# A change to a kernel

A Trainium2 kernel in Tile. Each change is traced through the code before it is run; then its result is given, and at the end why.

## The inputs

From the reference program:

~~~python
D_MODEL = 1024
BATCH = 1
SEQ = 256
DEPTH = 2
N_MEM = 256
HEAD_DIM = 64
N_MEM_HEADS = 4
MEM_WIDTH = N_MEM_HEADS * HEAD_DIM
CONV_WIDTH = D_MODEL - MEM_WIDTH
CONV_K = 3
N_Q_HEADS = CONV_WIDTH // HEAD_DIM
N_KV_HEADS = 4
GROUP = N_Q_HEADS // N_KV_HEADS
Q_WIDTH = N_Q_HEADS * HEAD_DIM
KV_WIDTH = N_KV_HEADS * HEAD_DIM
A_PROJ = 3 * CONV_WIDTH + MEM_WIDTH
B_PROJ = Q_WIDTH + MEM_WIDTH
WINDOW = 128
BLOCK = 128
REL_BUCKETS = 32
REL_MAX_DIST = 128
D_FF = ((8 * D_MODEL + 3 * 256 - 1) // (3 * 256)) * 256
N_A = DEPTH // 2
N_B = DEPTH - N_A
EPS = 1e-5
N_MIXERS = 2
N_ML_LAYERS = (DEPTH + 1) // 2
N_NSA_LAYERS = DEPTH // 2
RMS_EPS = 1e-6
LN_EPS = 1e-6
NEG_INF = -1e30
ML_INNER = 2 * D_MODEL
ML_HEADS = 4
ML_DH = ML_INNER // ML_HEADS
ML_CONV = 4
ML_QKV_BLK = 4
ML_NBLK = ML_INNER // ML_QKV_BLK
ML_CHUNK = 64
NSA_HEADS = 16
NSA_GROUPS = 4
NSA_HPG = NSA_HEADS // NSA_GROUPS
NSA_DK = 64
NSA_DV = 64
NSA_INNER = NSA_HEADS * NSA_DV
ROPE_DIM = NSA_DK // 4
def setup_inputs(seed=0):
    out = dict(first_inputs(seed))
    for name, value in second_inputs(seed + 1).items():
        if name != "x":
            out[name + "_2"] = value
    return out
def setup_inputs(seed=0):
    import zlib
    import numpy as np
    out = dict(_drawn_inputs(seed))
    spreads = {}
    factors = {'kv_norm': 3.934,
     'b_sinks': 6.75,
     'mem_norm': 7.967,
     'ml_conv_b_2': 3.077,
     'ml_ln_w_2': 5.395,
     'ml_skip_2': 8.0,
     'nsa_norm_2': 8.0,
     'nsa_b_gate_2': 8.0,
     'nsa_cmp_pe_2': 4.659,
     'final_norm_2': 2.957}
    for name, (base, spread) in spreads.items():
        noise = np.random.default_rng([zlib.crc32(name.encode()), seed]).standard_normal(out[name].shape)
        drawn = base * np.exp(spread * noise) if base else spread * noise
        out[name] = __import__('jax').numpy.asarray(drawn.astype(out[name].dtype))
    for name, factor in factors.items():
        out[name] = (out[name] * factor).astype(out[name].dtype)
    return out
~~~

## The kernel

This version passes the check below. Parts that the changes do not touch are left out, as marked.

~~~python
from contextlib import ExitStack
import numpy as np
import concourse.bass as bass
import concourse.tile as tile
from concourse import mybir
from concourse.masks import make_identity
from concourse._compat import with_exitstack
F32 = mybir.dt.float32
F32R = mybir.dt.float32r
AF = mybir.ActivationFunctionType
OP = mybir.AluOpType
AX = mybir.AxisListType
P = 128
S = 256
D = 1024
# ... lines 16 to 24 stand in the diff
    return out
def _phase_b(name, layer, nk, rows=None):
    rows = np.arange(nk * P) if rows is None else rows
    out = []
    for h in range(2):
        for i in range(nk // 2):
# ... lines 31 to 36 stand in the diff
    c = _blocks("a_w_in", 0, np.arange(1536, 2304))
    q = _blocks("a_w_in", 0, np.arange(2304, 2560))
# ... lines 39 to 54 left out
def _swa_blocks():
    k = _blocks("w_kv", None, np.arange(256))
    q = _blocks("b_w_q", 0, np.arange(768))
    m = _blocks("b_w_q", 0, np.arange(768, 1024))
# ... lines 59 to 67 stand in the diff
    return (3584 + 3 * h + b).reshape(-1)
def _nsa_blocks():
    def f(a, n):
        return _blocks("nsa_w_in_2", 0, np.arange(a, a + n))
    q, kc, vc = f(0, 1024), f(1024, 256), f(1280, 256)
    ks, kw, z = f(1536, 256), f(2048, 256), f(2560, 1024)
    gate = [("nsa_w_in_2", 0, _nsa_gate_cols())]
    first = kc + vc + ks + kw + gate
# ... lines 76 to 81 left out
def stream():
# ... lines 83 to 89 left out
    first, kk, rest = _swa_blocks()
    out += _phase_a(first[0])
    out += [("blk", b, 0) for b in kk[0]]
# ... lines 93 to 108 stand in the diff
    ws = np.zeros((len(specs), P, 1024), np.float32)
    def mat(name, layer):
        a = inputs[name]
        return a if layer is None else a[layer]
    for t, (kind, what, i) in enumerate(specs):
        if kind == "grp":
            v = ws[t].reshape(P, 2, 4, P)
            for b, (name, layer, cols) in enumerate(what):
                w = mat(name, layer)[256 * i:256 * i + 256][:, cols]
                v[:, :, b, :len(cols)] = w.reshape(2, P, len(cols)).transpose(1, 0, 2)
        elif kind == "blk":
            name, layer, cols = what
# ... lines 121 to 126 stand in the diff
            w = mat(name, layer)[rows][:, cols]
            v[:, :, :len(cols)] = w.reshape(2, P, len(cols)).transpose(1, 0, 2)
        else:
            v = ws[t].reshape(P, 2, 2, 256)
            w = inputs[what][:, 256 * i:256 * i + 256, 256:512]
            v[...] = w.reshape(2, 2, P, 256).transpose(2, 1, 0, 3)
    return ws
_SM = {}
# ... lines 135 to 141 stand in the diff
NSM = _n
def lay_small(inputs):
    sm = np.zeros((P, NSM), np.float32)
    def put(name, a):
        o, w = _SM[name]
        a = a.reshape(a.shape[0], -1)
        sm[:a.shape[0], o:o + w] = a
    def feat(v):
        return v.reshape(-1, P).T
    put("mem_norm", feat(inputs["mem_norm"]))
    for l in range(2):
        put("mix%d" % l, feat(inputs["norm_mix"][l]))
        put("ffn%d" % l, feat(inputs["norm_ffn"][l]))
    put("kvn", feat(inputs["kv_norm"]))
    put("fin", feat(inputs["final_norm"]))
# ... lines 157 to 167 stand in the diff
    wif = inputs["ml_w_if_2"][0].reshape(3, 4, P, 4, 8)
    put("wif", wif.transpose(2, 0, 1, 3, 4))
    put("sinks", np.broadcast_to(inputs["b_sinks"][0], (P, 12)))
# ... lines 171 to 201 left out
def kernel_body(ctx, tc, ws, xn, xT0, memn, memT0, small, band, rope, gfin, gfin2,
# ... lines 203 to 207 left out
    def dbg(name, ap):
        if dump is not None and name in dump:
            nc.sync.dma_start(dump[name], ap)
# ... lines 211 to 219 stand in the diff
    def acc(name="acc"):
        return bank("acc", name, 4)
    def trb(name="trb"):
        return bank("tr", name, 2)
    def att(name="att"):
        return bank("att", name, 2)
    def chunk(name, dt=F32):
        return cp.tile([P, 260], dt, tag="c", name=name)[:, :S]
    def col(name, w=1):
        return sm.tile([P, w], F32, tag="s%d" % w, name=name)
    def load_w():
        t = cur[0]
        cur[0] += 1
        raw = wp.tile([P, 1024], F32, tag="raw", name="raw")
        nc.sync.dma_start(raw, ws[t])
        hi = wp.tile([P, 1024], F32R, tag="hi", name="hi")
        lo = wp.tile([P, 1024], F32R, tag="lo", name="lo")
        nc.scalar.activation(hi, raw, AF.Copy)
        nc.vector.tensor_tensor(lo, raw, hi, op=OP.subtract)
        return specs[t][0], hi, lo
    smt = const.tile([P, NSM], F32, name="smt")
    def sv(name, i=0, n=1, rows=P):
        o = _SM[name][0]
        return smt[:rows, o + i:o + i + n]
# ... lines 244 to 247 left out
    ident = const.tile([P, P], F32, name="ident")
    make_identity(nc, ident)
    def split(src, name, gain=None):
        hi = chunk(name + "h", F32R)
        lo = chunk(name + "l", F32R)
# ... lines 253 to 260 left out
        hi = big.tile([P, 8, S], F32R, tag="xth", name="xth", bufs=2)
        lo = big.tile([P, 8, S], F32R, tag="xtl", name="xtl", bufs=2)
# ... lines 263 to 270 left out
    def transpose_x(src, tt, half, todo):
        pt = trb("xtp")
        for c in range(4):
            kc = 4 * half + c
            nc.tensor.transpose(pt[:, c * P:(c + 1) * P], src[:, kc * P:(kc + 1) * P], ident)
        for pair, gain in todo:
            for c in range(4):
                kc = 4 * half + c
                split_into(pair[0][:, kc, tt * P:(tt + 1) * P], pair[1][:, kc, tt * P:(tt + 1) * P],
                           pt[:, c * P:(c + 1) * P], gain[:, kc:kc + 1])
    def sumsq(src, half, ss, scale=1.0):
# ... lines 282 to 284 left out
    def rsq(ss, eps):
        v = col("var")
        nc.vector.tensor_tensor(v, ss[:, 0:1], ss[:, 1:2], op=OP.add)
        nc.vector.tensor_scalar(v, v, 1.0 / D, eps, op0=OP.mult, op1=OP.add)
        s = col("std")
# ... lines 290 to 295 stand in the diff
        for tt in range(2):
            nc.tensor.transpose(pt[:, tt * P:(tt + 1) * P], cols2[tt].to_broadcast([P, P]), ident)
        rb = wk.tile([P, S], F32, tag="rb", name="rb", bufs=2)
        nc.scalar.activation(rb, pt[:, :S], AF.Copy)
        rb8 = None
        if scale8:
            rb8 = wk.tile([P, S], F32, tag="rb8", name="rb8", bufs=2)
            nc.scalar.activation(rb8, pt[:, :S], AF.Copy, scale=0.125)
        return rb, rb8
    def mm3(o, lh, ll, rh, rl, start, stop):
# ... lines 306 to 311 stand in the diff
            kind, hi, lo = load_w()
            assert kind == "grp"
            for k2 in range(2):
                kc = 2 * i + k2
# ... lines 316 to 322 left out
    def proj_blk(pair, kinds, evac):
        for kd in kinds:
            kind, hi, lo = load_w()
            assert kind == "blk"
            a = acc()
            for kc in range(8):
# ... lines 329 to 334 stand in the diff
        for i in range(ntile):
            tiles.append(load_w())
        def one(i, tt):
            _, hi, lo = tiles[i]
            for k2 in range(2):
                kc = 2 * i + k2
                lh, ll = lhs(kc)
                o = k2 * 512
                s = slice(tt * P, tt * P + P)
                nc.tensor.matmul(accs[tt][:, :n], lh[:, s], hi[:, o:o + n], start=kc == 0, stop=False)
                nc.tensor.matmul(accs[tt][:, :n], lh[:, s], lo[:, o:o + n], start=False, stop=False)
                nc.tensor.matmul(accs[tt][:, :n], ll[:, s], hi[:, o:o + n], start=False,
                                 stop=kc == 2 * ntile - 1)
# ... lines 348 to 353 stand in the diff
            evac(tt, accs[tt][:, :n])
    x = [big.tile([P, D], F32, tag="x%d" % tt, name="x%d" % tt) for tt in range(2)]
    def residual(lhs, ntile, after):
        for h in range(2):
            def ev(tt, p, h=h):
                xs = x[tt][:, 512 * h:512 * h + 512]
# ... lines 360 to 365 stand in the diff
            self.pair = xt_pair()
            self.todo = [(self.pair, gain)]
            if gain2 is not None:
# ... lines 369 to 391 left out
    for kc in range(8):
# ... lines 393 to 395 left out
    for tt in range(2):
# ... lines 397 to 401 left out
    mrb, _ = bcast_row(mr)
# ... lines 403 to 406 left out
        for hh in range(2):
# ... lines 408 to 412 left out
    accs = [acc() for _ in range(4)]
    for i in range(4):
        _, hi, lo = load_w()
# ... lines 416 to 429 left out
    for tt in range(2):
# ... lines 431 to 434 left out
    for kc in range(8):
        split_into(nm0.pair[0][:, kc], nm0.pair[1][:, kc], xti[:, kc], sv("mix0", kc))
    for tt in range(2):
# ... lines 438 to 441 left out
    def softmax_tail(pr, sums, extra=None):
        rs = col("rs", 2)
# ... lines 444 to 455 stand in the diff
            for hh in range(2):
# ... lines 457 to 471 stand in the diff
            lg = pl.rearrange("p (h k) -> p h k", h=2)
            nc.vector.tensor_reduce(mx, lg, axis=AX.X, op=OP.max, negate=True)
            for hh in range(2):
# ... lines 475 to 481 stand in the diff
                v = MV[kb, l][:, (2 * b + hh) * 64:(2 * b + hh) * 64 + 64]
                nc.tensor.matmul(po[64 * hh:64 * hh + 64, :S], v, pts[kb][:, hh], start=kb == 0, stop=kb == 1)
        yT[6 + b] = split(po[:, :S], "ym")
    yT = [None] * 8
    tmp = {}
    def ev_a(kd, p):
        k, i = kd
# ... lines 489 to 495 stand in the diff
            nc.gpsimd.tensor_tensor(c, c, nm0.rb, op=OP.mult)
            tmp["c"] = c
        elif k == "u":
# ... lines 499 to 501 left out
            w = [sv("aconv", tap * 6 + i) for tap in range(3)]
            nc.scalar.activation(cv, v, AF.Copy, scale=w[2])
            nc.vector.scalar_tensor_tensor(cv[:, 1:], v[:, :S - 1], w[1], cv[:, 1:], op0=OP.mult, op1=OP.add)
# ... lines 505 to 517 stand in the diff
            k, i = kd
            t = chunk("ff")
            nc.vector.tensor_tensor(t, p, nm.rb, op=OP.mult)
# ... lines 521 to 529 left out
    nm = Norm(sv("ffn0", 0, 8), 1e-5)
# ... lines 531 to 540 left out
    y1 = [None] * 8
    def ev_b(kd, p):
# ... lines 543 to 550 left out
                nc.vector.tensor_tensor(KO[g][64:128], p[s], nm1.rb[s], op=OP.mult)
            return
# ... lines 553 to 579 stand in the diff
            for hh in range(2):
                h = 2 * i + hh
                nc.vector.tensor_tensor_reduce(pr[hh], lg[:, hh], bandt[h][:, S - n:], -1.0,
                                               nsink[:, h:h + 1], OP.add, OP.min, mx[:, hh:hh + 1])
                nc.scalar.activation(pr[hh], pr[hh], AF.Exp, scale=-1.0, bias=mx[:, hh:hh + 1],
                                     accum_out=sums[:, hh:hh + 1])
            es = col("es", 2)
            nc.vector.tensor_tensor(es, mx, sv("sinks", 2 * i, 2), op=OP.add)
# ... lines 588 to 601 stand in the diff
        b = chunk("band")
        nc.sync.dma_start(b, band[:, h])
        bandt.append(b)
    gft = big.tile([P, D], F32, tag="gf", name="gft", bufs=1)
    nc.sync.dma_start(gft, gfin.to_broadcast([P, D]))
    first, kk, rest = _swa_blocks()
    proj_a(nm1.pair, first[1], ev_b)
    proj_blk(nm1.pair2, kk[1], ev_b)
    def ev_v(tt, p):
# ... lines 611 to 620 stand in the diff
    nml = Norm(gml, 1e-5, final=True)
    ffn(1, nm, nml)
# ... lines 623 to 649 stand in the diff
    nc.gpsimd.memset(ones4, 1.0)
    mskT = const.tile([P, S], F32, name="mskT")
    nc.gpsimd.memset(mskT, 0.0)
    nc.gpsimd.affine_select(out=mskT[:, 0:P], in_=mskT[:, 0:P], compare_op=OP.is_ge, fill=NEG, base=0,
                            pattern=[[1, P]], channel_multiplier=-1)
    mskN = const.tile([P, S], F32, name="mskN")
    nc.gpsimd.memset(mskN, 0.0)
    nc.gpsimd.affine_select(out=mskN[:, P:S], in_=mskN[:, P:S], compare_op=OP.is_ge, fill=NEG, base=0,
                            pattern=[[-1, P]], channel_multiplier=1)
    xin = [None] * 16
    xc = [None] * 16
# ... lines 661 to 695 stand in the diff
            a = chunk("xin")
            nc.vector.tensor_tensor(a, p, nml.rb, op=OP.mult)
            cv = chunk("xc")
            w = [sv("mconv", tap * 16 + c) for tap in range(4)]
            nc.scalar.activation(cv, a, AF.Copy, scale=w[3])
            for d in range(1, 4):
                nc.vector.scalar_tensor_tensor(cv[:, d:], a[:, :S - d], w[3 - d], cv[:, d:],
                                               op0=OP.mult, op1=OP.add)
# ... lines 704 to 723 stand in the diff
        rt = chunk("rt")
        nc.gpsimd.memset(rt, 0.0)
        row = [chunk("row")[0:4] for i in range(5)]
        ip, xf, e, lf, bc = row
        nc.vector.tensor_scalar(ip, pr[0:4, 0:S], sv("bi", rows=4), None, op0=OP.add)
        nc.vector.tensor_scalar(xf, pr[0:4, S:2 * S], sv("bf", rows=4), None, op0=OP.add)
        nc.vector.scalar_tensor_tensor(e, xf, -1.0, xf, op0=OP.mult, op1=OP.max)
        nc.scalar.activation(e, e, AF.Exp, scale=-1.0)
        nc.vector.tensor_scalar(e, e, 1.0, None, op0=OP.add)
        nc.scalar.activation(lf, e, AF.Ln)
        nc.vector.scalar_tensor_tensor(lf, xf, 0.0, lf, op0=OP.min, op1=OP.subtract)
        nc.vector.tensor_tensor_scan(bc, ones4, lf, 0.0, OP.mult, OP.add)
        nc.vector.tensor_tensor(rt[0:4], ip, bc, op=OP.subtract)
        nc.vector.tensor_tensor_scan(e, rt[0:4], rt[0:4], 0.0, OP.max, OP.max)
# ... lines 738 to 749 stand in the diff
                                RC[:, tt, 32 + t:33 + t].to_broadcast([P, P]), ident)
        w0 = chunk("w0")
        w1 = chunk("w1")
        nc.vector.tensor_tensor(w0, pm[:, 0:S], mskT, op=OP.add)
# ... lines 754 to 759 stand in the diff
        for c in range(4):
            nc.tensor.matmul(pq[:, S:S + P], kt[4 * t + c][:, P:S], xc[4 * t + c][:, P:S],
                             start=c == 0, stop=c == 3)
# ... lines 763 to 768 stand in the diff
            for h, n in enumerate((257, 256)):
                nc.tensor.matmul(pn[h][:, :n], w0[:, tt * P:(tt + 1) * P], vnat[0, t, h][:, :n],
# ... lines 771 to 778 left out
            rd = col("rd")
# ... lines 780 to 785 left out
            nc.vector.tensor_scalar(v, v, 1e-6, None, op0=OP.add)
            nc.scalar.activation(v, v, AF.Sqrt)
            nc.vector.reciprocal(v, v)
            nc.vector.tensor_tensor(rd, rd, v, op=OP.mult)
            nb = col("nb")
            nc.vector.tensor_scalar(nb, mv[:, 0:1], rd, -1.0, op0=OP.mult, op1=OP.mult)
            hn[tt] = wk.tile([P, 512], F32, tag="hn", name="hn", bufs=2)
# ... lines 793 to 798 stand in the diff
                for tt in range(2):
                    o = ii * S + tt * P
                    i = 2 * hp + ii
                    nc.tensor.transpose(pt[:, o:o + P], hn[tt][:, i * P:(i + 1) * P], ident)
            for ii in range(2):
                c = 4 * t + 2 * hp + ii
                y = chunk("yml")
                nc.scalar.activation(y, pt[:, ii * S:(ii + 1) * S], AF.Copy, scale=sv("mlw", c))
# ... lines 807 to 815 stand in the diff
        w1t.append([])
# ... lines 817 to 826 left out
    nc.gpsimd.affine_select(out=cmask, in_=cmask, compare_op=OP.is_ge, fill=NEG, base=-31,
                            pattern=[[P, 2], [-16, 16]], channel_multiplier=1)
    valid = const.tile([P, 1], F32, name="valid")
    nc.gpsimd.memset(valid, 1.0)
    nc.gpsimd.affine_select(out=valid, in_=valid, compare_op=OP.is_ge, fill=0.0, base=-31,
                            pattern=[[1, 1]], channel_multiplier=1)
# ... lines 833 to 838 left out
    for br in ("ks", "kw"):
# ... lines 840 to 856 left out
    yn = [None] * 8
    ptc = [None] * 4
    def rope_to(q, outs):
# ... lines 860 to 864 left out
        for o, s in outs:
            nc.vector.tensor_tensor(o, a[s], sh[s], op=OP.add)
# ... lines 867 to 891 stand in the diff
        nc.scalar.activation(KCM[0:64, :, 0], kv4, AF.Copy)
        nc.scalar.activation(KCM[64:128, :, 1], kv4, AF.Copy)
        pv = att("vcmp")
# ... lines 895 to 899 left out
        for g in range(4):
# ... lines 901 to 907 stand in the diff
                o = tt * 64 + pp * 32
                nc.tensor.matmul(pl[:, o:o + 32], qn[2 * g + pp][:, tt * P:(tt + 1) * P],
                                 KCM[:, g].rearrange("p h c -> p (h c)"), start=True, stop=True)
        sc = wk.tile([P, 2, 4, 16], F32, tag="csc", name="csc", bufs=2)
        nc.vector.tensor_tensor(sc, pl[:, 0:P].rearrange("p (t h c) -> p t h c", t=2, h=4),
                                cmask.unsqueeze(2).to_broadcast([P, 2, 4, 16]), op=OP.add)
        mx = sm.tile([P, 2, 4], F32, tag="cmx", name="cmx")
        nc.vector.tensor_reduce(mx, sc, axis=AX.X, op=OP.max)
        nc.vector.tensor_tensor(sc, sc, mx.unsqueeze(3).to_broadcast([P, 2, 4, 16]), op=OP.subtract)
        nc.scalar.activation(sc, sc, AF.Exp)
        su = sm.tile([P, 2, 4], F32, tag="csu", name="csu")
        nc.vector.tensor_reduce(su, sc, axis=AX.X, op=OP.add)
        nc.vector.reciprocal(su, su)
        nc.vector.tensor_tensor(su, su, gate[:, :, 4 * g:4 * g + 4], op=OP.mult)
# ... lines 922 to 927 stand in the diff
        ptc[g] = chunk("ptc")
# ... lines 929 to 941 stand in the diff
                for hh in range(2):
                    nc.vector.tensor_tensor_reduce(pr[hh], lg[:, hh], mskN[:, S - n:], -1.0, -NEG,
                                                   OP.add, OP.min, mx[:, hh:hh + 1])
                    nc.scalar.activation(pr[hh], pr[hh], AF.Exp, scale=-1.0, bias=mx[:, hh:hh + 1],
                                         accum_out=sums[:, hh:hh + 1])
                rs = col("rs", 2)
                nc.vector.reciprocal(rs, sums)
                h0 = 16 * (1 + b) + 2 * i
# ... lines 950 to 963 stand in the diff
        yn[i] = split(y, "yn")
    def ev_n(kd, p):
        k, i = kd
        rb = nmn.rb
        if k in ("kc", "vc"):
            for g in (2 * i, 2 * i + 1):
                s = slice(64 * (g % 2), 64 * (g % 2) + 64)
# ... lines 971 to 977 stand in the diff
            outs = []
# ... lines 979 to 982 left out
        elif k == "g":
# ... lines 984 to 986 left out
            pt = trb("gtp")
# ... lines 988 to 997 left out
        else:
            szn[i] = chunk("szn")
# ... lines 1000 to 1008 stand in the diff
        for b in range(2):
# ... lines 1010 to 1016 left out
    def last(tt, h):
        sumsq(x[tt], h, fss[tt])
        if h == 1:
            r = rsq(fss[tt], 1e-6)
            for hh in range(2):
                xs = x[tt][:, 512 * hh:512 * hh + 512]
# ... lines 1023 to 1029 stand in the diff
    def tr(a):
        return np.ascontiguousarray(a[0].T.reshape(8, P, S).transpose(1, 0, 2))
# ... lines 1032 to 1046 left out
def kernel(**inputs):
# ... lines 1048 to 1052 left out
    for name, a in lay_inputs(inputs).items():
        arrays["in_%s_dram" % name] = a
        args.append(nc.dram_tensor("in_%s_dram" % name, a.shape, mybir.dt.from_np(a.dtype),
# ... lines 1056 to 1061 left out
~~~

## The check

Each version is built for the chip and then run in the instruction-level simulator with its race detector on. The run must end, and the outputs must be finite and agree with the reference within bounds. A version can fail by a data race, a semaphore race, a deadlock, NaN or inf, wrong values, a read of memory that it has not written, or a refusal by the build. The simulator fills memory that was never written with NaN and refuses most reads of bytes that still belong to an earlier tile. Tile gives a tile its slot at its first write; tiles of one tag take their slots in the order in which the code first writes them, while other ready work may be reordered; a deadlock over slots is found when the kernel is built.

## Change 1, to the kernel above

~~~diff
--- before.py
+++ after.py
@@ -16,9 +16,6 @@
 NEG = -1.0e30
 def _blocks(name, layer, cols):
     return [(name, layer, np.asarray(cols[i:i + P])) for i in range(0, len(cols), P)]
-def _ml_perm():
-    t, j, n = np.meshgrid(np.arange(4), np.arange(4), np.arange(128), indexing="ij")
-    return (512 * t + 4 * n + j).reshape(-1)
 def _phase_a(blocks):
     out = [("grp", blocks[:4], i) for i in range(4)]
     out += [("blk", b, 0) for b in blocks[4:]]
@@ -31,6 +28,9 @@
             out.append(("row", (name, layer, rows[i * 256:(i + 1) * 256],
                                 np.arange(512 * h, 512 * h + 512)), i))
     return out
+OUT_ORDER = [6, 7, 0, 1, 2, 3, 4, 5]
+def _phase_k(name, order):
+    return [("rowk", (name, 0, k), 0) for k in order]
 def _a_in_blocks():
     u = _blocks("a_w_in", 0, np.arange(0, 768))
     b = _blocks("a_w_in", 0, np.arange(768, 1536))
@@ -59,9 +59,8 @@
     first = m + q[0:2], [("m", 0), ("m", 1), ("q", 0), ("q", 1)]
     return first, (k, [("k", 0), ("k", 1)]), (q[2:], [("q", i) for i in range(2, 6)])
 def _ml_blocks():
-    pm = _ml_perm()
-    x = _blocks("ml_w_in_2", 0, pm)
-    z = _blocks("ml_w_in_2", 0, 2048 + pm)
+    x = _blocks("ml_w_in_2", 0, np.arange(2048))
+    z = _blocks("ml_w_in_2", 0, np.arange(2048, 4096))
     return x + z, [("x", i) for i in range(16)] + [("z", i) for i in range(16)]
 def _nsa_gate_cols():
     h, b = np.meshgrid(np.arange(16), np.arange(3), indexing="xy")
@@ -93,16 +92,16 @@
     out += [("row", ("w_kv", None, np.arange(i * 256, i * 256 + 256), np.arange(256, 512)), i)
             for i in range(4)]
     out += [("blk", b, 0) for b in rest[0]]
-    out += _phase_b("b_w_out", 0, 8)
+    out += _phase_k("b_w_out", OUT_ORDER)
     out += _phase_a(_ffn_blocks(1)[0]) + _phase_b("w_down", 1, 22)
     out += _phase_a(_ml_blocks()[0])
-    out += _phase_b("ml_w_out_2", 0, 16, _ml_perm())
+    out += _phase_k("ml_w_out_2", range(16))
     first, rest = _nsa_blocks()
     out += _phase_a(first[0])
     vcols = np.concatenate([np.arange(1792, 2048), np.arange(2304, 2560)])
     out += [("row", ("nsa_w_in_2", 0, np.arange(i * 256, i * 256 + 256), vcols), i) for i in range(4)]
     out += [("blk", b, 0) for b in rest[0]]
-    out += _phase_b("nsa_w_out_2", 0, 8)
+    out += _phase_k("nsa_w_out_2", range(8))
     return out
 def lay_stream(inputs):
     specs = stream()
@@ -121,6 +120,9 @@
             v = ws[t].reshape(P, 8, P)
             w = mat(name, layer)[:, cols]
             v[:, :, :len(cols)] = w.reshape(8, P, len(cols)).transpose(1, 0, 2)
+        elif kind == "rowk":
+            name, layer, k = what
+            ws[t] = mat(name, layer)[k * P:(k + 1) * P]
         elif kind == "row":
             name, layer, rows, cols = what
             v = ws[t].reshape(P, 2, 512)
@@ -135,7 +137,7 @@
 _n = 0
 for _name, _w in (("mem_norm", 8), ("mix0", 8), ("mix1", 8), ("ffn0", 8), ("ffn1", 8), ("kvn", 8),
                   ("fin", 8), ("mln", 8), ("nsan", 8), ("aconv", 18), ("mconv", 64), ("mcb", 16),
-                  ("mlw", 16), ("mskip", 16), ("wq", 64), ("wk", 64), ("wv", 64), ("wif", 384),
+                  ("mlw", 16), ("mskip", 16), ("wq", 64), ("wk", 64), ("wv", 64), ("wvt", 64), ("wif", 384),
                   ("sinks", 12), ("bgate", 1), ("bi", 1), ("bf", 1), ("pe", 32)):
     _SM[_name] = (_n, _w)
     _n += _w
@@ -157,11 +159,12 @@
     put("mln", feat(inputs["ml_norm_2"][0]))
     put("nsan", feat(inputs["nsa_norm_2"][0]))
     put("aconv", inputs["a_conv_w"][0].reshape(3, 6, P).transpose(2, 0, 1))
-    pm = _ml_perm()
-    put("mconv", inputs["ml_conv_w_2"][0][:, pm].reshape(4, 16, P).transpose(2, 0, 1))
-    put("mcb", feat(inputs["ml_conv_b_2"][0][pm]))
-    put("mlw", feat(inputs["ml_ln_w_2"][0][pm]))
-    put("mskip", feat(inputs["ml_skip_2"][0][pm]))
+    put("mconv", inputs["ml_conv_w_2"][0].reshape(4, 16, P).transpose(2, 0, 1))
+    put("mcb", feat(inputs["ml_conv_b_2"][0]))
+    put("mlw", feat(inputs["ml_ln_w_2"][0]))
+    put("mskip", feat(inputs["ml_skip_2"][0]))
+    wv = inputs["ml_w_v_2"][0].transpose(0, 2, 1).reshape(16, P, 4)
+    put("wvt", wv.transpose(1, 0, 2))
     for name in ("q", "k", "v"):
         w = inputs["ml_w_%s_2" % name][0].reshape(4, P, 4, 4)
         put("w" + name, w.transpose(1, 0, 2, 3))
@@ -211,9 +214,10 @@
     const = ctx.enter_context(tc.tile_pool(name="const", bufs=1))
     wp = ctx.enter_context(tc.tile_pool(name="wp", bufs=4))
     big = ctx.enter_context(tc.tile_pool(name="big", bufs=1))
-    cp = ctx.enter_context(tc.tile_pool(name="cp", bufs=66))
+    cp = ctx.enter_context(tc.tile_pool(name="cp", bufs=61))
     wk = ctx.enter_context(tc.tile_pool(name="wk", bufs=2))
     sm = ctx.enter_context(tc.tile_pool(name="sm", bufs=8))
+    dr = ctx.enter_context(tc.tile_pool(name="dr", bufs=1, space=bass.MemoryType.DRAM))
     ps = ctx.enter_context(tc.tile_pool(name="ps", bufs=1, space=bass.MemoryType.PSUM))
     def bank(tag, name, bufs):
         return ps.tile([P, 512], F32, tag=tag, name=name, bufs=bufs)
@@ -290,6 +294,9 @@
         nc.scalar.activation(s, v, AF.Sqrt)
         r = col("rst")
         nc.vector.reciprocal(r, s)
+        nc.vector.tensor_scalar(v, v, r, r, op0=OP.mult, op1=OP.mult)
+        nc.vector.tensor_scalar(v, v, -0.5, 1.5, op0=OP.mult, op1=OP.add)
+        nc.vector.tensor_tensor(r, r, v, op=OP.mult)
         return r
     def bcast_row(cols2, scale8=False):
         pt = trb("rbp")
@@ -306,6 +313,16 @@
         nc.tensor.matmul(o, lh, rh, start=start, stop=False)
         nc.tensor.matmul(o, lh, rl, start=False, stop=False)
         nc.tensor.matmul(o, ll, rh, start=False, stop=stop)
+    jobs = []
+    def tick(width=3):
+        for g in list(jobs[:width]):
+            try:
+                next(g)
+            except StopIteration:
+                jobs.remove(g)
+    def drain_to(done, width=3):
+        while not done():
+            tick(width)
     def proj_a(pair, kinds, evac):
         accs = [acc() for _ in range(4)]
         for i in range(4):
@@ -329,6 +346,7 @@
                 mm3(a[:, :S], hi[:, kc * P:kc * P + P], lo[:, kc * P:kc * P + P],
                     pair[0][:, kc], pair[1][:, kc], kc == 0, kc == 7)
             evac(kd, a[:, :S])
+            tick()
     def proj_nat(lhs, n, ntile, evac, tail):
         accs = [acc() for _ in range(2)]
         tiles = []
@@ -348,6 +366,7 @@
         for i in range(ntile - tail):
             for tt in range(2):
                 one(i, tt)
+            tick()
         for tt in range(2):
             for i in range(ntile - tail, ntile):
                 one(i, tt)
@@ -360,6 +379,35 @@
                 nc.vector.tensor_tensor(xs, p, xs, op=OP.add)
                 after(tt, h)
             proj_nat(lhs, 512, ntile, ev, min(2, ntile))
+    def residual_k(lhs, order, after, tail=2, width=3):
+        accs = [[acc() for _ in range(2)] for _ in range(2)]
+        late = []
+        n = len(order)
+        for m, kc in enumerate(order):
+            drain_to(lambda: lhs[kc] is not None, width)
+            kind, hi, lo = load_w()
+            assert kind == "rowk"
+            def one(tt, h, m=m, kc=kc, hi=hi, lo=lo):
+                s = slice(tt * P, tt * P + P)
+                c = slice(512 * h, 512 * h + 512)
+                o = accs[tt][h]
+                nc.tensor.matmul(o, lhs[kc][0][:, s], hi[:, c], start=m == 0, stop=False)
+                nc.tensor.matmul(o, lhs[kc][0][:, s], lo[:, c], start=False, stop=False)
+                nc.tensor.matmul(o, lhs[kc][1][:, s], hi[:, c], start=False, stop=m == n - 1)
+            if m < n - tail:
+                for tt in range(2):
+                    for h in range(2):
+                        one(tt, h)
+                tick(width)
+            else:
+                late.append(one)
+        for h in range(2):
+            for tt in range(2):
+                for one in late:
+                    one(tt, h)
+                xs = x[tt][:, 512 * h:512 * h + 512]
+                nc.vector.tensor_tensor(xs, accs[tt][h], xs, op=OP.add)
+                after(tt, h)
     class Norm:
         def __init__(self, gain, eps, scale8=False, gain2=None, final=False):
             self.eps, self.scale8, self.final = eps, scale8, final
@@ -444,12 +492,6 @@
         nc.vector.reciprocal(rs, sums)
         for hh in range(2):
             nc.vector.tensor_scalar(pr[hh], pr[hh], rs[:, hh:hh + 1], None, op0=OP.mult)
-    def probs(tt, n, name):
-        pl = att(name)
-        mx = col("mx", 2)
-        sums = col("sums", 2)
-        pr = [chunk("pr")[:, :n] for _ in range(2)]
-        return pl, mx, sums, pr
     def spread(pr, tt, nkb, pts):
         pt = trb("ptp")
         for kb in range(nkb):
@@ -457,15 +499,23 @@
                 o = (kb * 2 + hh) * P
                 nc.tensor.transpose(pt[:, o:o + P], pr[hh][:, kb * P:(kb + 1) * P], ident)
         for kb in range(nkb):
-            nc.scalar.activation(pts[kb][:, :, tt * P:(tt + 1) * P],
-                                 pt[:, kb * 256:kb * 256 + 256].rearrange("p (h q) -> p h q", h=2),
-                                 AF.Copy)
-    def pt_tiles():
-        return [wk.tile([P, 2, S], F32, tag="mpt%d" % kb, name="pts", bufs=2) for kb in range(2)]
+            src = pt[:, kb * 256:kb * 256 + 256].rearrange("p (h q) -> p h q", h=2)
+            dst = pts[kb]
+            if dst.shape[2] == S:
+                dst = dst[:, :, tt * P:(tt + 1) * P]
+            nc.scalar.activation(dst, src, AF.Copy)
+    def wide():
+        return wk.tile([P, 2, S], F32, tag="mpt", name="pts", bufs=6)
+    def narrow():
+        return chunk("ptn").rearrange("p (h q) -> p h q", h=2)
     def mem_attention(qT, l, b, yT):
-        pts = pt_tiles()
-        for tt in range(2):
-            pl, mx, sums, pr = probs(tt, S, "mlg")
+        pts = [wide(), wide()]
+        prs = []
+        for tt in range(2):
+            pl = att("mlg")
+            mx, sums = col("mx", 2), col("sums", 2)
+            pr = [chunk("pr") for _ in range(2)]
+            prs.append(pr)
             for hh in range(2):
                 nc.tensor.matmul(pl[:, hh * S:(hh + 1) * S], qT[:, tt * P:(tt + 1) * P], MK[l][b][hh],
                                  start=True, stop=True)
@@ -475,7 +525,10 @@
                 nc.scalar.activation(pr[hh], lg[:, hh], AF.Exp, bias=mx[:, hh:hh + 1],
                                      accum_out=sums[:, hh:hh + 1])
             softmax_tail(pr, sums)
-            spread(pr, tt, 2, pts)
+            yield
+        for tt in range(2):
+            spread(prs[tt], tt, 2, pts)
+            yield
         po = att("mpv")
         for kb in range(2):
             for hh in range(2):
@@ -489,7 +542,7 @@
         if k == "q":
             q = chunk("qm")
             nc.vector.tensor_tensor(q, p, nm0.rb8, op=OP.mult)
-            tmp["q", i] = q
+            jobs.append(mem_attention(q, 0, i, yT))
         elif k == "c":
             c = chunk("cc")
             nc.vector.tensor_tensor(c, p, nm0.rb, op=OP.mult)
@@ -505,13 +558,12 @@
             nc.vector.scalar_tensor_tensor(cv[:, 2:], v[:, :S - 2], w[0], cv[:, 2:], op0=OP.mult, op1=OP.add)
             nc.gpsimd.tensor_tensor(cv, cv, nm0.rb, op=OP.mult)
             tmp["cv"] = cv
-            if i in (2, 3):
-                mem_attention(tmp["q", i - 2], 0, i - 2, yT)
         else:
             y = chunk("yy")
             nc.vector.tensor_tensor(y, p, tmp["cv"], op=OP.mult)
             yT[i] = split(y, "yt")
     proj_a(nm0.pair, _a_in_blocks()[1], ev_a)
+    drain_to(lambda: not jobs)
     def ffn(l, nm, after):
         gT = []
         def ev(kd, p):
@@ -553,27 +605,24 @@
         q = chunk("qq")
         nc.vector.tensor_tensor(q, p, nm1.rb8, op=OP.mult)
         if k == "m":
-            tmp["q", i] = q
+            jobs.append(mem_attention(q, 1, i, y1))
         else:
             qs[i] = q
             if i > 1:
-                if i == 2:
-                    swa(0)
-                    swa(1)
-                if i == 4:
-                    mem_attention(tmp["q", 0], 1, 0, y1)
-                if i == 5:
-                    mem_attention(tmp["q", 1], 1, 1, y1)
-                swa(i)
+                jobs.append(swa(i))
     nsink = const.tile([P, 12], F32, name="nsink")
     nc.vector.tensor_scalar(nsink, sv("sinks", 0, 12), -1.0, None, op0=OP.mult)
     def swa(i):
-        pts = pt_tiles()
+        pts = [wide(), narrow()]
         g2 = [(2 * i + hh) // 3 for hh in range(2)]
+        prs = []
         for tt in range(2):
             n = P * (1 + tt)
-            pl, mx, sums, pr = probs(tt, n, "slg")
+            pl = att("slg")
             lg = pl.rearrange("p (h k) -> p h k", h=2)[:, :, :n]
+            mx, sums = col("mx", 2), col("sums", 2)
+            pr = [chunk("pr")[:, :n] for _ in range(2)]
+            prs.append(pr)
             for hh in range(2):
                 kk = (KE, KO)[hh][g2[hh]]
                 nc.tensor.matmul(lg[:, hh], qs[i][:, tt * P:(tt + 1) * P], kk[:, :n], start=True, stop=True)
@@ -588,14 +637,17 @@
             nc.scalar.activation(es, es, AF.Exp)
             nc.vector.tensor_tensor(sums, sums, es, op=OP.add)
             softmax_tail(pr, sums)
-            spread(pr, tt, 1 + tt, pts)
+            yield
+        for tt in range(2):
+            spread(prs[tt], tt, 1 + tt, pts)
+            yield
         po = att("spv")
         for hh in range(2):
             v = VN[0][:, g2[hh] * 64:g2[hh] * 64 + 64]
             nc.tensor.matmul(po[64 * hh:64 * hh + 64, :S], v, pts[0][:, hh], start=True, stop=False)
         for hh in range(2):
             v = VN[1][:, g2[hh] * 64:g2[hh] * 64 + 64]
-            nc.tensor.matmul(po[64 * hh:64 * hh + 64, P:S], v, pts[1][:, hh, P:S], start=False, stop=True)
+            nc.tensor.matmul(po[64 * hh:64 * hh + 64, P:S], v, pts[1][:, hh], start=False, stop=True)
         y1[i] = split(po[:, :S], "ys")
     bandt = []
     for h in range(12):
@@ -611,10 +663,11 @@
         VN[tt] = chunk("vn")
         nc.scalar.activation(VN[tt], p, AF.Copy, scale=nm1.r[tt])
     proj_nat(lambda kc: (nm1.pair2[0][:, kc], nm1.pair2[1][:, kc]), S, 4, ev_v, 0)
+    jobs.append(swa(0))
+    jobs.append(swa(1))
     proj_blk(nm1.pair, rest[1], ev_b)
     nm = Norm(sv("ffn1", 0, 8), 1e-5)
-    order = [6, 7, 0, 1, 2, 3, 4, 5]
-    residual(lambda kc: y1[kc], 4, nm)
+    residual_k(y1, OUT_ORDER, nm)
     dbg("x_mix1", x[0])
     gml = const.tile([P, 8], F32, name="gml")
     nc.vector.tensor_tensor(gml, sv("fin", 0, 8), sv("mln", 0, 8), op=OP.mult)
@@ -623,27 +676,50 @@
     dbg("x_b1", x[0])
     def w4(name):
         return sv(name, 0, 64).rearrange("p (t i j) -> p t i j", t=4, i=4)
-    def bc4(a, axis):
-        return a
     wif = sv("wif", 0, 384).rearrange("p (s t i g) -> p s t i g", s=3, t=4, i=4)
     AM = const.tile([P, 4, 4, 4], F32, name="am")
     t4 = const.tile([P, 4, 4, 4], F32, name="t4")
     for i in range(4):
-        a = w4("wq")[:, :, i, :].unsqueeze(3).to_broadcast([P, 4, 4, 4])
-        b = w4("wk")[:, :, i, :].unsqueeze(2).to_broadcast([P, 4, 4, 4])
+        a = w4("wk")[:, :, i, :].unsqueeze(3).to_broadcast([P, 4, 4, 4])
+        b = w4("wq")[:, :, i, :].unsqueeze(2).to_broadcast([P, 4, 4, 4])
         nc.gpsimd.tensor_tensor(AM if i == 0 else t4, a, b, op=OP.mult)
         if i:
             nc.gpsimd.tensor_tensor(AM, AM, t4, op=OP.add)
-    WF = [const.tile([P, 4, 4, 32], F32, name="wf%d" % s) for s in range(2)]
+    RA = const.tile([P, 16, 4], F32, name="ra")
+    dA = dr.tile([4, P, 16], F32, name="da")
+    nc.sync.dma_start(dA.rearrange("t n c -> n t c"), AM.rearrange("p t a b -> p t (a b)"))
+    nc.sync.dma_start(RA, dA.rearrange("t (k m) (j c) -> (m j) (t k) c", k=4, j=4))
+    WF = []
     t8 = const.tile([P, 4, 4, 8], F32, name="t8")
     for s, names in ((0, (("wq", 0), ("wk", 1))), (1, (("wv", 2),))):
-        nc.gpsimd.memset(WF[s], 0.0)
+        f = const.tile([P, 4, 4, 8], F32, name="f%d" % s)
+        first = True
         for name, src in names:
             for i in range(4):
                 a = w4(name)[:, :, i, :].unsqueeze(3).to_broadcast([P, 4, 4, 8])
                 b = wif[:, src, :, i, :].unsqueeze(2).to_broadcast([P, 4, 4, 8])
-                nc.gpsimd.tensor_tensor(t8, a, b, op=OP.mult)
-                nc.gpsimd.tensor_tensor(WF[s][:, :, :, 0:8], WF[s][:, :, :, 0:8], t8, op=OP.add)
+                nc.gpsimd.tensor_tensor(f if first else t8, a, b, op=OP.mult)
+                if not first:
+                    nc.gpsimd.tensor_tensor(f, f, t8, op=OP.add)
+                first = False
+        d = dr.tile([4, P, 32], F32, name="df%d" % s)
+        nc.sync.dma_start(d.rearrange("t n c -> n t c"), f.rearrange("p t j g -> p t (j g)"))
+        w = const.tile([P, 16, 32], F32, name="wf%d" % s)
+        nc.gpsimd.memset(w, 0.0)
+        nc.sync.dma_start(w[:, :, 0:8], d.rearrange("t (k m) (j g) -> (m j) (t k) g", k=4, j=4))
+        WF.append(w)
+    bmask = const.tile([P, 32], F32, name="bmask")
+    nc.gpsimd.memset(bmask, 1.0)
+    nc.gpsimd.affine_select(out=bmask, in_=bmask, compare_op=OP.is_ge, fill=0.0, base=0,
+                            pattern=[[-4, 32]], channel_multiplier=1)
+    nc.gpsimd.affine_select(out=bmask, in_=bmask, compare_op=OP.is_ge, fill=0.0, base=3,
+                            pattern=[[4, 32]], channel_multiplier=-1)
+    def blockdiag(r, c):
+        b = chunk("bd")[:, :P]
+        nc.gpsimd.tensor_tensor(b.rearrange("p (m j) -> p m j", j=4),
+                                bmask.unsqueeze(2).to_broadcast([P, 32, 4]),
+                                r[:, c:c + 1, :].to_broadcast([P, 32, 4]), op=OP.mult)
+        return b
     sel = const.tile([P, 32], F32, name="sel")
     nc.vector.tensor_reduce(sel, ident.rearrange("p (c r) -> p r c", c=4), axis=AX.X, op=OP.add)
     ones4 = const.tile([4, S], F32, name="ones4")
@@ -661,35 +737,39 @@
     kt = [None] * 16
     sz = [None] * 16
     vnat = {}
-    def mix4(dst, srcs, w):
-        nc.scalar.activation(dst, srcs[0], AF.Copy, scale=w[:, 0:1])
-        for j in range(1, 4):
-            nc.vector.scalar_tensor_tensor(dst, srcs[j], w[:, j:j + 1], dst, op0=OP.mult, op1=OP.add)
+    wvt = sv("wvt", 0, 64).rearrange("p (c i) -> p c i", c=16)
     def ml_head(t):
-        vts = []
-        for i in range(4):
-            v = chunk("vT")
-            mix4(v, xin[4 * t:4 * t + 4], w4("wv")[:, t, i, :])
-            vts.append(v)
-        for tt in range(2):
-            pt = trb("vtp")
-            for i in range(4):
-                nc.tensor.transpose(pt[:, i * P:(i + 1) * P], vts[i][:, tt * P:(tt + 1) * P], ident)
+        bds = [blockdiag(wvt, 4 * t + j) for j in range(4)]
+        bda = [blockdiag(RA, 4 * t + j) for j in range(4)]
+        for tt in range(2):
+            pv = att("pv")
+            for j in range(4):
+                nc.tensor.matmul(pv[:, j * P:(j + 1) * P], xin[4 * t + j][:, tt * P:(tt + 1) * P], bds[j],
+                                 start=True, stop=True)
             for h in range(2):
                 v = cp.tile([P, 260], F32, tag="c", name="vnat")
-                nc.scalar.activation(v[:, 0:256], pt[:, 256 * h:256 * h + 256], AF.Copy)
+                nc.scalar.activation(v[:, 0:256], pv[:, 256 * h:256 * h + 256], AF.Copy)
                 if h == 0:
                     nc.gpsimd.memset(v[:, 256:257], 1.0)
                 vnat[tt, t, h] = v
-        for j in range(4):
-            k = chunk("kt")
-            mix4(k, xc[4 * t:4 * t + 4], AM[:, t, j, :])
-            kt[4 * t + j] = k
+            yield
+        for jp in range(2):
+            pk = att("pk")
+            for j in (2 * jp, 2 * jp + 1):
+                c = 4 * t + j
+                o = (j % 2) * S
+                nc.tensor.matmul(pk[:, o:o + S], bda[j], xc[c], start=True, stop=True)
+                kt[c] = chunk("kt")
+                nc.scalar.activation(kt[c], pk[:, o:o + S], AF.Copy)
+            yield
         for s, src in ((0, xc), (1, xin)):
             for g in range(4):
-                nc.tensor.matmul(pg[32 * g:32 * g + 32, :S], WF[s][:, t, g, :], src[4 * t + g],
+                nc.tensor.matmul(pg[32 * g:32 * g + 32, :S], WF[s][:, 4 * t + g, :], src[4 * t + g],
                                  start=t == 0 and s == 0, stop=t == 3 and s == 1, tile_position=(0, 32 * g))
-    pg = att("gates")
+        if t == 3:
+            yield
+            yield from ml_gates()
+    pg = trb("gates")
     def ev_ml(kd, p):
         k, c = kd
         if k == "x":
@@ -704,20 +784,19 @@
             nc.scalar.activation(cv, cv, AF.Silu, bias=sv("mcb", c))
             xin[c], xc[c] = a, cv
             if c % 4 == 3:
-                ml_head(c // 4)
+                jobs.append(ml_head(c // 4))
         else:
             zt = chunk("zt")
             nc.vector.tensor_tensor(zt, p, nml.rb, op=OP.mult)
             nc.scalar.activation(zt, zt, AF.Silu)
             sz[c] = zt
-            if c == 0:
-                ml_gates()
             if c % 4 == 3:
-                ml_score(c // 4)
+                jobs.append(ml_score(c // 4))
     RC = const.tile([P, 2, P], F32, name="rc")
     def ml_gates():
         gs = chunk("gs")
         nc.vector.tensor_copy(gs, pg[:, :S])
+        yield
         pr = att("gsum")
         nc.tensor.matmul(pr[0:4, 0:S], sel[:, 0:4], gs, start=True, stop=True)
         nc.tensor.matmul(pr[0:4, S:2 * S], sel[:, 4:8], gs, start=True, stop=True)
@@ -738,12 +817,17 @@
         nc.vector.tensor_scalar(rt[32:36], e, -1.0, None, op0=OP.mult)
         nc.vector.tensor_tensor(xf, bc, e, op=OP.add)
         nc.scalar.activation(rt[64:68], xf, AF.Exp, scale=-1.0)
+        yield
+        yield
         pt = trb("rtp")
         for tt in range(2):
             nc.tensor.transpose(pt[:, tt * P:(tt + 1) * P], rt[:, tt * P:(tt + 1) * P], ident)
         nc.scalar.activation(RC, pt[:, :S].rearrange("p (t c) -> p t c", t=2), AF.Copy)
+        tmp["gates"] = True
     yml = [None] * 16
     def ml_score(t):
+        while "gates" not in tmp:
+            yield
         pm = trb("mb")
         for tt in range(2):
             nc.tensor.transpose(pm[:, tt * P:(tt + 1) * P],
@@ -754,6 +838,7 @@
         nc.vector.tensor_tensor(w1[:, :P], pm[:, P:S], mskT[:, 0:P], op=OP.add)
         nc.scalar.activation(w0, w0, AF.Exp, bias=RC[:, 0, t:t + 1])
         nc.scalar.activation(w1[:, :P], w1[:, :P], AF.Exp, bias=RC[:, 1, t:t + 1])
+        yield
         pq = att("qk")
         for c in range(4):
             nc.tensor.matmul(pq[:, 0:S], kt[4 * t + c][:, 0:P], xc[4 * t + c], start=c == 0, stop=c == 3)
@@ -763,6 +848,7 @@
         sc = 512.0 ** -0.5
         nc.vector.scalar_tensor_tensor(w0, pq[:, 0:S], sc, w0, op0=OP.mult, op1=OP.mult)
         nc.vector.scalar_tensor_tensor(w1[:, :P], pq[:, S:S + P], sc, w1[:, :P], op0=OP.mult, op1=OP.mult)
+        yield
         hn = [None, None]
         for tt in range(2):
             pn = [att("num%d" % h) for h in range(2)]
@@ -793,6 +879,7 @@
             for h in range(2):
                 nc.scalar.activation(hn[tt][:, h * 256:h * 256 + 256], pn[h][:, :256], AF.Identity,
                                      scale=rd, bias=nb)
+            yield
         for hp in range(2):
             pt = trb("htp")
             for ii in range(2):
@@ -807,9 +894,10 @@
                 nc.vector.scalar_tensor_tensor(y, xc[c], sv("mskip", c), y, op0=OP.mult, op1=OP.add)
                 nc.gpsimd.tensor_tensor(y, y, sz[c], op=OP.mult)
                 yml[c] = split(y, "yl")
+            yield
     proj_a(nml.pair, _ml_blocks()[1], ev_ml)
     nmn = Norm(sv("nsan", 0, 8), 1e-6, scale8=True)
-    residual(lambda kc: yml[kc], 8, nmn)
+    residual_k(yml, range(16), nmn)
     dbg("x_ml", x[0])
     w1t = []
     for kv in range(2):
@@ -867,25 +955,29 @@
     def compress():
         hid = {}
         for kv, name in enumerate(("kc", "vc")):
-            X = [chunk("X") for _ in range(4)]
             ph = att("hid")
             for m4 in range(4):
-                Xv = X[m4].rearrange("p (m g c) -> p m g c", m=4, g=4)
+                X = chunk("X")
+                Xv = X.rearrange("p (m g c) -> p m g c", m=4, g=4)
                 nc.gpsimd.memset(Xv[:, :, :, 15:16], 0.0)
                 for mm in range(4):
                     m = 4 * m4 + mm
                     src = KC[name][:, :, 2 * m:2 * m + 225:16]
                     nc.vector.tensor_scalar(Xv[:, mm, :, 0:15], src, sv("pe", kv * 16 + m), None, op0=OP.add)
-                    nc.tensor.matmul(ph[0:64, 0:P], X[m4][:, mm * 64:mm * 64 + 64],
+                    nc.tensor.matmul(ph[0:64, 0:P], X[:, mm * 64:mm * 64 + 64],
                                      w1t[kv][m // 2][:, (m % 2) * P:(m % 2) * P + P],
                                      start=m == 0, stop=m == 15)
             h = wk.tile([64, P], F32, tag="hid", name="hid", bufs=2)
             nc.scalar.activation(h, ph[0:64, 0:P], AF.Silu)
+            hid[name] = h
+            yield
+        for name in ("kc", "vc"):
             pt = trb("hidT")
-            nc.tensor.transpose(pt[:, 0:64], h, ident[0:64, 0:64])
+            nc.tensor.transpose(pt[:, 0:64], hid[name], ident[0:64, 0:64])
             ht = wk.tile([P, 64], F32, tag="hidT", name="hidT", bufs=2)
             nc.scalar.activation(ht, pt[:, 0:64], AF.Copy)
             hid[name] = ht
+        yield
         pk = att("kcmp")
         nc.tensor.matmul(pk[0:64, 0:64], w2t[:, 0], hid["kc"], start=True, stop=True)
         kv4 = pk[0:64, 0:64].rearrange("p (g c) -> p g c", g=4)
@@ -901,7 +993,10 @@
             for hh in range(4):
                 nc.scalar.activation(VCM[g][32 * hh:32 * hh + 16, hh * 64:hh * 64 + 64],
                                      pv[32 * hh:32 * hh + 16, g * 64:g * 64 + 64], AF.Copy)
+        tmp["cmp"] = True
     def cmp_group(g):
+        while "cmp" not in tmp:
+            yield
         pl = att("clg")
         for tt in range(2):
             for pp in range(2):
@@ -922,6 +1017,8 @@
         pc = pcm[g % 2]
         nc.vector.tensor_tensor(pc[:, :, :, 0:16], sc, su.unsqueeze(3).to_broadcast([P, 2, 4, 16]),
                                 op=OP.mult)
+        yield
+        yield
         pt = trb("ctp")
         for tt in range(2):
             nc.tensor.transpose(pt[:, tt * P:(tt + 1) * P], pc[:, tt].rearrange("p h c -> p (h c)"), ident)
@@ -929,13 +1026,16 @@
         nc.scalar.activation(ptc[g], pt[:, :S], AF.Copy)
     def nsa_pair(i):
         g = i // 2
-        pts = {}
-        for b, br in enumerate(("ks", "kw")):
-            pts[b] = pt_tiles()
-            for tt in range(2):
-                n = P * (1 + tt)
-                pl, mx, sums, pr = probs(tt, n, "nlg")
+        pts = [[wide(), narrow()] for _ in range(2)]
+        prs = {}
+        for tt in range(2):
+            n = P * (1 + tt)
+            for b, br in enumerate(("ks", "kw")):
+                pl = att("nlg")
                 lg = pl.rearrange("p (h k) -> p h k", h=2)[:, :, :n]
+                mx, sums = col("mx", 2), col("sums", 2)
+                pr = [chunk("pr")[:, :n] for _ in range(2)]
+                prs[b, tt] = pr
                 for hh in range(2):
                     nc.tensor.matmul(lg[:, hh], qr[i][:, tt * P:(tt + 1) * P], KEO[br, g][hh][:, :n],
                                      start=True, stop=True)
@@ -950,14 +1050,20 @@
                 nc.vector.tensor_tensor(rs, rs, gate[:, tt, h0:h0 + 2], op=OP.mult)
                 for hh in range(2):
                     nc.vector.tensor_scalar(pr[hh], pr[hh], rs[:, hh:hh + 1], None, op0=OP.mult)
-                spread(pr, tt, 1 + tt, pts[b])
+            yield
+        for tt in range(2):
+            for b in range(2):
+                spread(prs[b, tt], tt, 1 + tt, pts[b])
+            yield
+        while ptc[g] is None:
+            yield
         po = att("npv")
         nc.tensor.matmul(po[:, :S], VCM[g][:, (i % 2) * P:(i % 2) * P + P], ptc[g], start=True, stop=False)
         for b in range(2):
             for kb in range(2):
                 for hh in range(2):
                     v = VS[kb, b][:, g * 64:g * 64 + 64]
-                    nc.tensor.matmul(po[64 * hh:64 * hh + 64, kb * P:S], v, pts[b][kb][:, hh, kb * P:S],
+                    nc.tensor.matmul(po[64 * hh:64 * hh + 64, kb * P:S], v, pts[b][kb][:, hh],
                                      start=False, stop=(b == 1 and kb == 1))
         y = chunk("yn")
         nc.vector.tensor_tensor(y, po[:, :S], szn[i], op=OP.mult)
@@ -971,7 +1077,7 @@
                 nc.vector.tensor_tensor(KC[k][0:64, g], p[s], rb[s], op=OP.mult)
                 nc.vector.tensor_tensor(KC[k][64:128, g, 0:S - 1], p[s, 1:S], rb[s, 1:S], op=OP.mult)
             if k == "vc" and i == 1:
-                compress()
+                jobs.append(compress())
         elif k in ("ks", "kw"):
             a = chunk("kra")
             nc.vector.tensor_tensor(a, p, rb, op=OP.mult)
@@ -1000,9 +1106,9 @@
             nc.vector.tensor_tensor(szn[i], p, rb, op=OP.mult)
             nc.scalar.activation(szn[i], szn[i], AF.Silu)
             if i % 2:
-                cmp_group(i // 2)
-                nsa_pair(i - 1)
-                nsa_pair(i)
+                jobs.append(cmp_group(i // 2))
+                jobs.append(nsa_pair(i - 1))
+                jobs.append(nsa_pair(i))
     first, rest = _nsa_blocks()
     proj_a(nmn.pair, first[1], ev_n)
     def ev_vs(tt, p):
@@ -1023,7 +1129,7 @@
                 nc.vector.scalar_tensor_tensor(xs, xs, r, gf2[:, 512 * hh:512 * hh + 512],
                                                op0=OP.mult, op1=OP.mult)
             nc.sync.dma_start(out[tt * P:(tt + 1) * P], x[tt])
-    residual(lambda kc: yn[kc], 4, last)
+    residual_k(yn, range(8), last)
     assert cur[0] == len(specs)
 def lay_inputs(inputs):
     inputs = {k: np.asarray(v) for k, v in inputs.items()}
~~~

### Trace

1. Hunks in diff order.
 - Host layout: `_ml_perm` goes, `_phase_k` adds "rowk" rows, and `wvt` (64 columns) joins `smt`.
 - Pools: `cp` goes from 66 to 61 slots, and DRAM pool `dr` is added.
 - `rsq` gains a Newton step on `v` and `r`.
 - `jobs`, `tick`, `drain_to`: generators are advanced once per projection block, three at a time.
 - `residual_k` holds four "acc" banks.
 - Attention helpers: tag "mpt" has 6 bufs, `narrow()` is a chunk, and `mem_attention` and `swa` become generators.
 - ML set-up: `AM`, `RA`, `WF`, `bmask` and `blockdiag` go through DRAM.
 - `ml_head`, `ml_gates` and `ml_score` become generators; `pg` moves to tag "tr".
 - `compress`, `cmp_group` and `nsa_pair` become generators; the last residual becomes `residual_k`.

2. Stream order. `residual_k(y1, OUT_ORDER, nm)` meets rowk tiles packed with the same `OUT_ORDER`, and the other two calls use `range(16)` and `range(8)` on both sides. Each rowk tile is 128 rows by 1024 columns, and `hi[:, c]` with c of width 512 fills one 2 KiB bank. Four banks match four "acc" bufs, and the jobs run inside the loop use only "att" and "tr".

3. Newton step: `v*r*r`, then `-0.5*.+1.5`, then `r*=`. Here `v` is still mean+eps, since Sqrt wrote `s`. This refines 1/sqrt(v) and is legal on VectorE.

4. DRAM re-layout. Is "(m j)" expressible as one stride? In `dA` m steps 16 and j steps 4 with count 4, so 16 = 4*4 merges into one step. In `df` m steps 32 and j steps 8, which merges too. In `dA` (t k) merges as 2048 = 4*512. Partition 4m+j of chunk 4t+k then holds block 32k+m, which matches natural channel order 512t+128k+4m+j. `bmask` keeps 0 <= p-4m <= 3. The tiles are written by the GpSimd operations or the DMA before `blockdiag` or the matmul reads them, under the same names.

5. Attention tiles. `narrow()` has shape [P,2,128], so `spread` writes it whole; it is used only at kb=1, tt=1. `po[..., P:S]` is 128 wide and matches. "mpt" needs at most 2 tiles per job times 3 jobs = 6, its bufs. Each "att" or "tr" tile is read within the segment that writes it, apart from `pg`, which holds one "tr" bank from its first matmul to the `gs` copy, while `ml_head` otherwise uses only "att". That closes.

6. ML schedule. The stream packs four groups then single blocks, so the printed `tick()` in `proj_blk` runs after x4..x15 and z0..z15. Head 2 is appended at x11 and ends at its fifth step, at x15. Head 3 is appended at x15: x15 tt0, z0 tt1, z1 and z2 the two `pk` steps, z3 the `pg` matmuls and the added `yield`, z4 `gs`, z5 the scan rows, z6 the second bare `yield`, z7 `rtp` and `tmp["gates"] = True`.

7. Are 61 chunks enough there? At z5: xc 16, kt 16, vnat 16, sz 6, rt and rows 6 make 60, since `gs` was last read before `rt` is written. At z8: 48 + sz 9 + four w tiles = 61, exactly the pool. The following tick runs `qk` and frees eight kt. No overflow follows from the printed lines.

8. Score jobs. `jobs.append(ml_score(c // 4))` runs at z3 for score 0 and at z7 for score 1, both before that block's tick. Score 0 spins on `while "gates" not in tmp: yield` through z3..z6. At z7 the tick's list is [head 3, score 0, score 1]: head 3 sets the flag, then both scores pass the loop and run their first segment. From there they advance in lockstep.

9. Which tiles live across the score's yields? The `pq` bank is read before its yield. `hn` is different: `hn[tt] = wk.tile([P, 512], F32, tag="hn", name="hn", bufs=2)` is unchanged, the new `yield` sits inside `for tt in range(2)`, and the readers come after the loop: `nc.tensor.transpose(pt[:, o:o + P], hn[tt][:, i * P:(i + 1) * P], ident)`, with both tt read for every hp. So `hn[0]` of a head lives from its tt=0 step to the last hp step.

10. Run of tag "hn" by hand. z8: both scores do `qk`. z9: score 0 writes its hn[0] (first slot), then score 1 writes its hn[0] (second slot). z10: score 0 writes hn[1], the third live tile of two slots. For a slot, score 0's hn[0] must be released; its readers are score 0's hp transposes, and those at hp=1 share their loop with reads of hn[1], and the hp=0 ones also read hn[1]. The other occupant, score 1's hn[0], waits on score 1's hn[1], which is first written after score 0's hn[1] in tag order. Neither can be released.

11. Could reordering rescue it? First writes of one tag keep code order, so score 1's hn[0] precedes score 0's hn[1] on every schedule. Could the old form have had this? There `ml_score(0)` ran wholly before `ml_score(1)`, so two slots covered one head. The interleave removes that.

12. Remaining places. `compress` puts two `h` in tag "hid" (2 bufs), enough. `hidT` has 2. `cmp_group` leaves `pcm[g % 2]` live over two yields, but its pairs wait for `ptc[g]`, so `cmp_group(g)` ends before `cmp_group(g + 2)` starts. `nsa_pair` waits for `ptc[g]`, whose job stands ahead of it in `jobs`, so the Python loop ends.

13. Weighing: the arithmetic, layouts and PSUM use hold as far as printed. The circular wait on the two "hn" slots is forced by code order and comes before any run, at the build's slot allocation. The forecast is a deadlock over slots.

Verdict before the run: it deadlocks (chance of passing: 5 in 100).

### Result

The version deadlocked.

~~~text
DeadlockException: Deadlock detected!
Tile num0_8381 (needed by I-8383, InstMatmult from kernel.py::856) is waiting for a slot of tag 'att' of pool 'ps' (bufs=2); all of that tag's slots are held by num0_8355, num1_8356.
Tile mb_8483 (needed by I-8484, InstMatmult from kernel.py::833) is waiting for a slot of tag 'tr' of pool 'ps' (bufs=2); all of that tag's slots are held by htp_8441, htp_8462.
Tile hn_8378 (needed by I-8379, InstActivation from kernel.py::880) is waiting for a slot of tag 'hn' (without tag= or offset=, a tile's tag is its name) of pool 'wk' (bufs=2); all of that tag's slots are held by hn_8294, hn_8318.
Tile hi_8946 (needed by I-8948, InstActivation from kernel.py::241) is waiting for a slot of tag 'hi' (without tag= or offset=, a tile's tag is its name) of pool 'wp' (bufs=4); all of that tag's slots are held by hi_8771, hi_8821, hi_8863, hi_8907.
Tile raw_9037 (needed by I-9038, InstDMACopy from kernel.py::238) is waiting for a slot of tag 'raw' (without tag= or offset=, a tile's tag is its name) of pool 'wp' (bufs=4); all of that tag's slots are held by raw_8944, raw_8983, raw_9001, raw_9019.
If the tiles on a line above must be live at the same time, raise bufs= for their tag or give some of them another tag.
  line 1164, in kernel: with _tile.TileContext(nc) as tc:
~~~

## Trying a fix

Steps 9 to 11 already found this: `hn_8378` needs a slot of tag 'hn' (bufs=2), held by `hn_8294` and `hn_8318`. The 'att', 'tr', 'hi' and 'raw' lines queue behind it. Two scores need four `hn` slots; the idle six-slot tag "mpt" has equal-sized slots.

~~~diff
--- before.py
+++ after.py
@@ -876,5 +876,5 @@
             nb = col("nb")
             nc.vector.tensor_scalar(nb, mv[:, 0:1], rd, -1.0, op0=OP.mult, op1=OP.mult)
-            hn[tt] = wk.tile([P, 512], F32, tag="hn", name="hn", bufs=2)
+            hn[tt] = wk.tile([P, 512], F32, tag="mpt", name="hn", bufs=6)
             for h in range(2):
                 nc.scalar.activation(hn[tt][:, h * 256:h * 256 + 256], pn[h][:, :256], AF.Identity,
~~~

Scores 0 and 1 hold four `hn` tiles from z10 to z12. Score 2 starts at z11 and first writes `hn` at z13, after the hp reads of both, so six slots suffice. The attention jobs use "mpt" before and after this phase. A slot of [P, 2, S] is as large as [P, 512], so SBUF use falls by two tiles. The main risk is the 61-slot `cp` pool in the interleaved NSA phase, which the first fault hid. Chance of passing: 72 in 100.

The patched version passed the check.

The run confirms that six shared "mpt" slots clear the cycle and that 61 chunks suffice, NSA phase included; the patched version was not run on a chip. In 'tr', `htp_8441` and `htp_8462` hold the slots, and the `hp` 1 transposes, which are also needed to free each `hn[0]`, need one. The patch cures the fault and keeps the interleave; `hn` and attention tiles now share slots. No other printed place needs mending.

## Why change 1 failed

Rule, from the check and the message: a tile takes its slot at its first write, in code order within a tag, and returns it after its last access.

Before the change `ml_score(0)` was traced whole before `ml_score(1)`, so two `hn` slots covered the single head in flight. With a `yield` inside `for tt in range(2)`, both `hn[0]` are written before either `hn[1]`.

The cycle closes in tag 'hn', and tag 'tr' is held as well. Releasing an `hn[0]` also needs its `hp` 1 transposes, hence a second "htp" tile per score. Tag 'tr' has two slots, both taken by the scores' `hp` 0 tiles: the waiting `mb_8483` is the first 'tr' tile of score 2, traced right after them at z11, and the `hp` 1 tiles come later still. Each `hp` 0 tile waits for a transpose of its score's own missing `hn[1]`.

On a chip. The build stops while the instructions are being ordered, so no program exists and nothing reaches a chip.

The trace in hindsight. The forecast was right, and steps 9 and 10 decided it. In step 10, "share their loop with reads of hn[1]" does hold `hn[0]`, because the transposes of one `hp` write one bank of one tile and keep their order. The full 'tr' tag, printed in the message, blocks the `hp` 1 tiles as well. "the hp=0 ones also read hn[1]" is loose: each transpose reads one tile. Step 1 is wrong that `bmask` and `blockdiag` go through DRAM: `bmask` is built in place by GpSimd, and `blockdiag` multiplies it into a chunk.

The recounts of steps 7 and 8 hold: 16+16+16+6+6 = 60, 48+9+4 = 61, and both scores start at z7. Step 6's tick points rest partly on left-out lines of `proj_a`, and step 7's totals on unprinted chunks. The patched version passed with `cp` still at 61, so step 7's tight count did no harm.

To carry over. When a straight-line routine becomes a generator advanced alongside others, count for every tag the tiles live across each `yield` times the jobs in flight, and check that the tiles needed to release them, PSUM banks included, can still get slots.
